# A change to a kernel

A Trainium2 kernel in Tile. Each change is traced through the code before it is run; then its result is given, and at the end why.

## The inputs

From the reference program:

~~~python
D_MODEL = 1024
BATCH = 1
SEQ = 2048
DEPTH = 1
CHUNK = 64
MEM_LEN = 256
FOX_HEADS = 8
FOX_HEAD_DIM = 64
FOX_WIDTH = FOX_HEADS * FOX_HEAD_DIM
POOL_WIDTH = D_MODEL - FOX_WIDTH
POOL_WINDOWS = (2, 4, 8, 16)
POOL_GROUPS = len(POOL_WINDOWS)
POOL_GROUP_DIM = POOL_WIDTH // POOL_GROUPS
IN_COLS = 3 * FOX_WIDTH + POOL_WIDTH + FOX_HEADS
MEM_HEADS = 4
MEM_HEAD_DIM = 128
MEM_WIDTH = MEM_HEADS * MEM_HEAD_DIM
D_FF = ((-(-8 * D_MODEL // 3) + 255) // 256) * 256
Q_BLOCK = 128
EPS = 1e-6
kernel_name = "fox_pool_hybrid_encoder"
_drawn_inputs = setup_inputs
def setup_inputs(seed: int = 0) -> dict:
    key = jax.random.key(seed)
    ks = jax.random.split(key, 24)
    f32 = jnp.float32
    D = D_MODEL
    def nrm(k, shape, fan_in):
        return jax.random.normal(k, shape, f32) * (fan_in ** -0.5)
    def gain(k, shape):
        return 1.0 + 0.05 * jax.random.normal(k, shape, f32)
    return {
        "x": jax.random.normal(ks[0], (BATCH, SEQ, D), f32),
        "mem": jax.random.normal(ks[1], (BATCH, MEM_LEN, D), f32),
        "g_mix": gain(ks[2], (DEPTH, D)),
        "w_in": nrm(ks[3], (DEPTH, D, IN_COLS), D),
        "b_forget": 3.0 + 0.5 * jax.random.normal(ks[4], (DEPTH, FOX_HEADS), f32),
        "g_q_fox": gain(ks[5], (DEPTH, FOX_HEAD_DIM)),
        "g_k_fox": gain(ks[6], (DEPTH, FOX_HEAD_DIM)),
        "w_pool": nrm(ks[7], (DEPTH, POOL_GROUPS, POOL_GROUP_DIM, POOL_GROUP_DIM), POOL_GROUP_DIM),
        "pool_scale": gain(ks[8], (DEPTH, POOL_WIDTH)),
        "w_out": nrm(ks[9], (DEPTH, D, D), D),
        "g_mem_q": gain(ks[10], (DEPTH, D)),
        "g_mem_kv": gain(ks[11], (DEPTH, D)),
        "w_mem_q": nrm(ks[12], (DEPTH, D, MEM_WIDTH), D),
        "w_mem_kv": nrm(ks[13], (DEPTH, D, 2 * MEM_WIDTH), D),
        "g_q_mem": gain(ks[14], (DEPTH, MEM_HEAD_DIM)),
        "g_k_mem": gain(ks[15], (DEPTH, MEM_HEAD_DIM)),
        "w_mem_out": nrm(ks[16], (DEPTH, MEM_WIDTH, D), MEM_WIDTH),
        "g_ffn": gain(ks[17], (DEPTH, D)),
        "w_gate_up": nrm(ks[18], (DEPTH, D, 2 * D_FF), D),
        "w_down": nrm(ks[19], (DEPTH, D_FF, D), D_FF),
    }
def setup_inputs(seed=0):
    import zlib
    import numpy as np
    out = dict(_drawn_inputs(seed))
    spreads = {}
    factors = {'g_q_fox': 6.075,
     'g_k_fox': 5.966,
     'g_mem_q': 8.0,
     'g_mem_kv': 8.0,
     'g_q_mem': 8.0,
     'g_k_mem': 8.0,
     'g_ffn': 8.0}
    for name, (base, spread) in spreads.items():
        noise = np.random.default_rng([zlib.crc32(name.encode()), seed]).standard_normal(out[name].shape)
        drawn = base * np.exp(spread * noise) if base else spread * noise
        out[name] = __import__('jax').numpy.asarray(drawn.astype(out[name].dtype))
    for name, factor in factors.items():
        out[name] = (out[name] * factor).astype(out[name].dtype)
    return out
~~~

## The kernel

This version passes the check below. Parts that the changes do not touch are left out, as marked.

~~~python
from contextlib import ExitStack
import concourse.bass as bass
import concourse.tile as tile
from concourse import mybir
from concourse.masks import make_identity
from concourse._compat import with_exitstack
F32 = mybir.dt.float32
F32R = mybir.dt.float32r
AF = mybir.ActivationFunctionType
ALU = mybir.AluOpType
AX = mybir.AxisListType
PSUM = bass.MemoryType.PSUM
DRAM = bass.MemoryType.DRAM
P = 128
S = 2048
D = 1024
KD = D // P
NT = S // P
H = 8
DH = 64
FOXW = H * DH
POOLW = D - FOXW
NG = 4
MEM = 256
MH = 4
MW = MH * P
FF = 2816
NF = FF // P
EPS = 1e-6
BIG = 3.0e38
QKVF = 3 * FOXW + H
ZB = QKVF // 4
@with_exitstack
def block_kernel(ctx: ExitStack, tc: tile.TileContext, x, xT, memT, cols, rows, w_qkvf, w_p, w_pool, w_out,
                 w_mem_q, w_mem_kv, w_mem_out, w_gu, w_down, g_ffn_row, out):
    nc = tc.nc
    EN = mybir.EngineType
    in_order = lambda *more: tc.manual_schedule(engines={EN.PE, *more})
    act, dve, pool, pe, sp = nc.scalar, nc.vector, nc.gpsimd, nc.tensor, nc.sync
    def opened(stack, name, bufs=1, **kw):
# ... lines 41 to 46 stand in the diff
        (sh, sl), (mh, ml) = st, mv
        pe.matmul(ps, lhsT=sh, rhs=mh, start=first, stop=False, skip_group_check=goes_on)
        pe.matmul(ps, lhsT=sh, rhs=ml, start=False, stop=False, skip_group_check=goes_on)
        pe.matmul(ps, lhsT=sl, rhs=mh, start=False, stop=last, skip_group_check=goes_on)
    def rsqrt(outp, ms, inv_n=None):
        if inv_n is not None:
            pool.tensor_scalar(out=ms, in0=ms, scalar1=inv_n, scalar2=EPS, op0=ALU.mult, op1=ALU.add)
        else:
            pool.tensor_scalar(out=ms, in0=ms, scalar1=EPS, scalar2=None, op0=ALU.add)
        n = ms.shape[-1]
        pool.tensor_tensor(out=outp, in0=ms, in1=mhalf[:, :n], op=ALU.pow)
    cst = opened(ctx, "cst")
    dr = opened(ctx, "dr", space=DRAM)
    colt = cst.tile([P, 32], F32, name="colt")
    sp.dma_start(colt[:], cols)
    rowt = cst.tile([P, 200], F32, name="rowt")
    g_mix, g_mem_q, g_mem_kv = (colt[:, 8 * i:8 * i + 8] for i in range(3))
    pscale, gq_mem, gk_mem = colt[:, 24:28], colt[:, 28:29], colt[:, 29:30]
    gqf, gkf, bfor = rowt[:, 0:64], rowt[:, 64:128], rowt[:, 128:136]
    pinv = rowt[:, 136:200].rearrange("p (g t) -> p g t", g=NG)
    ident = cst.tile([P, P], F32, name="ident")
    make_identity(nc, ident[:])
    ones = cst.tile([P, P], F32, name="ones")
    pool.memset(ones[:], 1.0)
    gffn = cst.tile([P, KD], F32, name="gffn")
    mhalf = cst.tile([P, 16], F32, name="mhalf")
    pool.memset(mhalf[:], -0.5)
    gqs = cst.tile([P, 2, DH], F32, name="gqs")
    identr = cst.tile([P, P], F32R, name="identr")
    gqm = cst.tile([P, 1], F32, name="gqm")
    def more_constants():
        dve.tensor_copy(identr[:], ident[:])
        dve.tensor_scalar(out=gqs[:, 0, :], in0=gqf, scalar1=-(DH ** -0.5), scalar2=None, op0=ALU.mult)
        dve.tensor_copy(gqs[:, 1, :], gkf)
        dve.tensor_scalar(out=gqm[:], in0=gq_mem, scalar1=P ** -0.5, scalar2=None, op0=ALU.mult)
    rstd = cst.tile([P, NT], F32, name="rstd")
    fl = cst.tile([P, H, NT], F32, name="fl")
    qkT = [dr.tile([4, P, S], F32, name=f"qkT{n}") for n in range(2 * H // 4)]
    vd = dr.tile([H, P, NT, P], F32, name="vd")
    cd = dr.tile([P, P], F32, name="cd")
    ld = [dr.tile([P, 4], F32, name=f"ld{n}") for n in range(4 * H)]
    mkvd = dr.tile([4, P, 1024], F32, name="mkvd")
    catT = [dr.tile([FOXW, 512], F32, name=f"catT{n}") for n in range(4)]
    h1d = [dr.tile([P, D], F32, name=f"h1d{n}") for n in range(NT)]
    h2d = [dr.tile([P, D], F32, name=f"h2d{n}") for n in range(NT)]
    xTk = xT.rearrange("(k p) t -> p k t", p=P)
    B = 256
    hps = ExitStack()
    hpa = opened(hps, "hpa")
    def slab(n, pl=None, dt=F32):
        n = ("qs", "kh", "kl", "cb")[n]
        return (pl or hpa).tile([P, S], dt, tag=n, name=n, bufs=1)
    xstack, lstack = ExitStack(), ExitStack()
    zp = opened(lstack, "zp")
    xp = opened(xstack, "xp", side="right")
    class Slots:
        def __init__(self, pl, shape, name, n):
            self.pl, self.shape, self.name = pl, shape, name
            self.free = list(range(n))
        def take(self, dt):
            n = self.free.pop(0)
            return n, self.pl.tile(self.shape, dt, tag=f"{self.name}{n}", name=f"{self.name}{n}", bufs=1)
    xsl = Slots(xp, [P, 2, B], "xl", 9)
    xlow = []
    def x_load(b, src=xTk, qs=range(4)):
        while len(xlow) > 4:
            xsl.free.append(xlow.pop(0))
        tiles = []
        for q in qs:
            n, raw = xsl.take(F32)
            sp.dma_start(raw[:], src[:, 2 * q:2 * q + 2, b * B:(b + 1) * B])
            tiles.append((n, raw))
        return tiles
    def x_split(tiles, part=None, qs=range(4)):
        for q in qs:
# ... lines 122 to 124 left out
            if part is not None:
                sq = xp.tile([P, 2, B], F32, tag="xsq", name="xsq", bufs=2)[:] if q else part
                act.activation(sq, raw[:], AF.Square, scale=1.0 / 32.0)
                if q:
                    pool.tensor_tensor(out=part, in0=part, in1=sq, op=ALU.add)
            m, lo = xsl.take(F32R)
            sub_hi(lo[:], raw[:], hi[:])
            xsl.free.append(n)
            xlow.append(m)
            tiles[q] = hi, lo
    def x_part(tiles, k):
        return tuple(t_[:, k % 2] for t_ in tiles[k // 2])
    def x_parts(tiles):
        return tuple(zip(*(x_part(tiles, k) for k in range(KD))))
    def split_gain(hi, lo, raw, gain):
        act.activation(hi, raw, AF.Copy, scale=gain)
        dve.scalar_tensor_tensor(out=lo, in0=raw, scalar=gain, in1=f(hi), op0=ALU.mult, op1=ALU.subtract)
    def split(hi, lo, raw, gain=None, eng=None):
        if gain is None:
            act.copy(hi, raw)
            sub_hi(lo, raw, hi, eng)
        else:
            split_gain(hi, lo, raw, gain)
# ... lines 148 to 152 left out
    with ExitStack() as c0:
# ... lines 154 to 177 left out
        def load_kv(k):
            wk[k] = w_in_hi(k, F32)[:, :2 * MW]
            sp.dma_start(wk[k], w_mem_kv[k * P:(k + 1) * P, :])
        def split_kv(k):
            t_ = slab(k % 3, dt=F32R)
            hi, lo = t_[:, :2 * MW], t_[:, 2 * MW:]
            w_ = MW if k == 0 else 2 * MW
            for c in range(0, 2 * MW, w_):
                split(hi[:, c:c + w_], lo[:, c:c + w_], wk[k][:, c:c + w_], g_mem_kv[:, k:k + 1])
            return hi, lo
        def load_w_in(k):
            n, raw = wsl.take(F32) if k < KD - 1 else (None, slab(3))
            w_raw[k] = n, raw[:, :QKVF]
            sp.dma_start(w_raw[k][1], w_qkvf[k * P:(k + 1) * P, :])
        def split_w_in(k):
# ... lines 193 to 195 left out
            split(whi[k][:], wlo[k][:], raw, g_mix[:, k:k + 1])
            wsl.free.append(n)
# ... lines 198 to 209 left out
        for k in range(KD):
# ... lines 211 to 213 left out
            elif k < 4:
                x_split(mt, mpart[:], (k,))
            wh, wl = split_kv(k)
            if k == 0:
                act.activation(mpart[:], raw[:], AF.Square, scale=1.0 / 32.0)
# ... lines 219 to 221 left out
            for m in range(2):
                ms_ = slice(m * P, (m + 1) * P)
                for a in range(2):
                    as_ = slice(a * MW, (a + 1) * MW)
# ... lines 226 to 228 left out
            if k == 1:
                sp.dma_start(rowt[:], rows.partition_broadcast(P))
# ... lines 231 to 242 left out
        sp.dma_start(gffn[:], g_ffn_row.rearrange("(k p) -> p k", p=P))
        mks_ = [slab(n, dt=F32R)[:].rearrange("p (a c) -> p a c", a=2) for n in (2, 0)]
        mkv = [t_[:, a] for t_ in mks_ for a in range(2)]
        mkh, mkl = (t_.rearrange("p (h m) -> p h m", h=MH) for t_ in mkv[:2])
        mvh, mvl = (t_.rearrange("p (m c) -> p m c", m=2) for t_ in mkv[2:])
        mks, msk = ([zp.tile([P, MH, P], F32, tag="st", name="mks", bufs=4) for _ in range(2)] for _ in range(2))
        for m in range(2):
            act.activation(mks[m][:].rearrange("p h d -> p (h d)"), kv[m][0][:], AF.Copy, scale=mr[:, m:m + 1])
            split_gain(mvh[:, m], mvl[:, m], kv[m][1][:], mr[:, m:m + 1])
        for n in range(2, 4):
            sp.dma_start(mkvd[n], f(mkv[n]))
# ... lines 254 to 263 left out
        def mem_keys():
            for m in range(2):
                tp = tpp.tile([P, MH, P], F32, tag="tp", name="tp", bufs=3)
                for h in range(MH):
                    pe.transpose(tp[:, h], mks[m][:, h], ident[:])
                ms_ = slice(m * P, (m + 1) * P)
                split_gain(mkh[:, :, ms_], mkl[:, :, ms_], tp[:], gk_mem)
            for n in range(2):
                sp.dma_start(mkvd[n], f(mkv[n]))
        with ExitStack() as c1:
            zpp = opened(xstack, "zpp", space=PSUM)
            def project(i, j, hs, ls, ns, k_outer=False):
                zps = {n: zpp.tile([P, ZB], F32, tag="z", name="zps", bufs=4) for n in ns}
                ts = slice(j * P, (j + 1) * P)
                for k, n in ([(k, n) for k in range(KD) for n in ns] if k_outer else [(k, n) for n in ns for k in range(KD)]):
                    sl = slice(n * ZB, (n + 1) * ZB)
                    mm3(zps[n][:], (hs[k][:, ts], ls[k][:, ts]), (whi[k][:, sl], wlo[k][:, sl]), k == 0, k == KD - 1)
                return zps
            def scaled(i, zps):
                z = slab(i % 2)
                for n in zps:
                    act.activation(z[:, n * ZB:(n + 1) * ZB], zps[n][:], AF.Copy, scale=rstd[:, i:i + 1])
# ... lines 286 to 292 left out
            def normed_heads(i, z):
                vq = slab(3)
                vr = vq[:, :1024].bitcast(F32R).rearrange("p (h a d) -> p h a d", h=H, a=2)
                zv = z[:, 1024:1536].rearrange("p (h d) -> p h d", h=H)
                act.copy(vr[:, :, 0, :], zv)
                sub_hi(vr[:, :, 1, :], zv, vr[:, :, 0, :])
                sp.dma_start(vd[:, :, i, :].rearrange("h p c -> p h c"), vq[:, :1024].rearrange("p (h c) -> p h c", h=H))
# ... lines 300 to 302 left out
                act.activation(qn, z[:, :1024], AF.Square, scale=0.125)
                ms = zp.tile([P, 2 * H], F32, tag="zms", name="zms", bufs=2)
                dve.tensor_reduce(out=ms[:], in_=qf, axis=AX.X, op=ALU.add)
                rq = zp.tile([P, 2 * H], F32, tag="zrq", name="zrq", bufs=2)
                rsqrt(rq[:], ms[:])
                return z, qn, rq
            def gained_heads(z, qn, rq):
                qf = qn.rearrange("p (h d) -> p h d", d=DH)
                qa = qn.rearrange("p (a h d) -> p a h d", a=2, h=H)
                dve.tensor_tensor(out=qf, in0=z[:, :1024].rearrange("p (h d) -> p h d", d=DH),
                                  in1=rq[:].unsqueeze(2).to_broadcast([P, 2 * H, DH]), op=ALU.mult)
                dve.tensor_tensor(out=qa, in0=qa, in1=gqs[:].unsqueeze(2).to_broadcast([P, 2, H, DH]),
                                   op=ALU.mult)
            def head_parts(z, qn, rq):
                qf = qn.rearrange("p (h d) -> p h d", d=DH)
                zr = slab(2, dt=F32R)[:].rearrange("p (h a d) -> p h a d", h=2 * H, a=2)
# ... lines 319 to 324 left out
            def to_heads(i, zr, qs):
                for q in qs:
                    st = zp.tile([P, 4, P], F32, tag="st", name="st", bufs=4)
                    tp = tpp.tile([P, 4, P], F32, tag="tp", name="tp", bufs=3)
                    for e in range(4):
                        pe.transpose(tp[:, e, :].bitcast(F32R),
                                     zr[:, 4 * q + e].rearrange("p a d -> p (a d)"), identr[:])
                    act.copy(st[:], tp[:])
                    sp.dma_start(qkT[q][:, :, i * P:(i + 1) * P].rearrange("h p t -> p h t"), st[:])
# ... lines 334 to 343 left out
            def load_w_p(k):
# ... lines 345 to 350 left out
                sp.dma_start(w_raw[k], w_p[k * P:(k + 1) * P, :])
            def split_w_p(k):
                split(wph[k][:], wpl[k][:], w_raw[k], g_mix[:, k:k + 1])
            def stat_diag(b):
                diag = xp.tile([P, 2, B], F32, tag="xsq", name="diag", bufs=2)[:, 0].rearrange("p (j t) -> p j t", j=2)
                for j in range(2):
                    dve.tensor_scalar(out=diag[:, j], in0=ident[:], scalar1=rstd[:, 2 * b + j:2 * b + j + 1],
# ... lines 358 to 378 left out
            def cumulated():
                HN = H * NT
# ... lines 381 to 387 left out
                act.activation(e[:], e[:], AF.Exp)
                act.activation(e[:], e[:], AF.Ln, bias=ones[:, 0:1], scale=1.0)
                dve.tensor_tensor(out=e[:], in0=mn[:], in1=e[:], op=ALU.subtract)
                yield
                tots = pt.tile([P, H, NT], F32, name="tots")
                car = pt.tile([P, H, NT], F32, name="car")
# ... lines 394 to 405 left out
                pe.transpose(ctp[:], e[:], ident[:])
                dve.tensor_copy(mn[:], ctp[:])
                sp.dma_start(cd[:], mn[:])
# ... lines 409 to 412 left out
            for b in range(NB):
                hs, ls = x_parts(xt)
                for j in range(2):
# ... lines 416 to 418 left out
                    elif b < NPRE:
                        put_w_p(wp, b)
                        load_w_p(b)
                    elif b == NB - 1:
# ... lines 423 to 450 left out
                    elif b < NPRE:
# ... lines 452 to 468 left out
            sp.dma_start(raw_pool[:], w_pool.rearrange("g c d -> c g d"))
            x_split(xt, qs=range(2))
            wop_raw = []
            for g in range(NG):
                wop_raw.append(pt.tile([P, D], F32, tag="xr", name="wr", bufs=4))
                sp.dma_start(wop_raw[g][:], w_out[FOXW + g * P:FOXW + (g + 1) * P, :])
# ... lines 475 to 479 left out
    cdr = cd[:].rearrange("(h i) t -> h (i t)", h=H)
    def load_values(h):
        v = hp.tile([P, NT, P], F32R, tag="v", name="v", bufs=2)
        sp.dma_start(f(v[:]), vd[h])
        return v
    def load_head(h, pl, queue=sp):
        qs, kh, kl = (slab(n, pl, F32R) for n in range(3))
        cb = slab(3, pl)
# ... lines 488 to 491 left out
        queue.dma_start(cb[:], cdr[h].partition_broadcast(P))
        return qs, kh, kl, cb
    with xstack:
        def split_part(pl, raw, name):
            hi = pl.tile([P, 512], F32R, name=name + "h")
            lo = pl.tile([P, 512], F32R, name=name + "l")
            split(hi[:], lo[:], raw)
            return hi, lo
        wpool = split_part(wp2, raw_pool[:].rearrange("p a c -> p (a c)"), "wpool")
        wph2, wpl2 = (t_[:].rearrange("p (g d) -> p g d", g=NG) for t_ in wpool)
# ... lines 502 to 537 left out
        def out_pool(b, poh, pol):
            for j in range(2):
                i = 2 * b + j
                ts = slice(j * P, (j + 1) * P)
                if b < NB - 1:
                    xr = pt.tile([P, D], F32, tag="xr", name="xr", bufs=4)[:]
                    sp.dma_start(xr, x[i * P:(i + 1) * P, :])
                else:
                    xr = x_last[:, j]
                for a in range(2):
                    ps = tpp.tile([P, 512], F32, tag="tp", name="oo", bufs=3)
                    for g in range(NG):
                        mm3(ps[:], (poh[:, g, ts], pol[:, g, ts]), (wop[g, a][0][:], wop[g, a][1][:]),
                            g == 0, g == NG - 1)
                    as_ = slice(a * 512, (a + 1) * 512)
                    dve.tensor_tensor(out=xr[:, as_], in0=ps[:], in1=xr[:, as_], op=ALU.add)
                (pool if b < NB - 1 else sp).dma_start(h1d[i][:], xr)
        with in_order():
            mixed, mxs, pos, wop = {}, {}, {}, {}
            for n in range(NB + 3):
                if 0 < n < NB:
                    hs, ls = nxt
                    zs = [zpp.tile([P, 2, B], F32, tag="z", name="zp", bufs=4) for _ in range(2)]
                    project_p(hs, ls, zs, range(KD), range(2))
                    if n == 1:
                        to_heads(NT - 1, zr, range(4))
                    if n + 1 < NB:
                        rbp = stat_bcast(diag)
                    project_p(hs, ls, zs, range(KD), range(2, 4))
                    if n + 1 < NB:
                        xt = x_load(n + 1)
                        x_split(xt)
                    pT = columns(n, zs, rb, pT)
                    if n + 1 < NB:
                        rb = stat_rows(rbp)
                    if n <= 3:
                        next(cum)
                if n + 1 < NB:
                    nxt = x_parts(xt)
                if n == 5:
                    head0 = load_head(0, hpa)
                if n == NB:
                    lstack.close()
                    hp = opened(hps, "hp")
                    x_last = hp.tile([P, 2, D], F32, tag="v", name="xr", bufs=2)
                    sp.dma_start(x_last[:], x[(NT - 2) * P:, :].rearrange("(j p) c -> p j c", p=P))
                    v0 = load_values(0)
                if n - 3 >= 0:
                    out_pool(n - 3, *pos.pop(n - 3))
                if 0 <= n - 2 < NB:
                    pos[n - 2] = pooled(*mxs.pop(n - 2))
                if 0 <= n - 1 < NB:
                    mxs[n - 1] = mixed_parts(mixed.pop(n - 1))
                if n == 0:
                    rb = stat_rows(stat_bcast(stat_diag(1)))
                if n + 2 < NB:
                    diag = stat_diag(n + 2)
                if n < NB:
                    mixed[n] = windows(n, pT)
                if n == 1:
                    for a in range(2):
                        for g in range(NG):
                            wop[g, a] = split_part(wq_, wop_raw[g][:, a * 512:(a + 1) * 512], f"wop{g}{a}")
    LEAD, LAG = 22, 3
    EX, X2, INV = 7, 2, 2
    BACK, SCALE = 22, 12
    SHARE = 8
    rest, last_parts = [], []
    hpb = opened(hps, "hpb")
    wof, wq, cats = {}, {}, {}
    def load_cat(i):
        c = (wdp.tile([P, NT, P], F32R, tag="wd", name="v", bufs=1) if i == 1 else
             hp.tile([P, NT, P], F32R, tag="v", name="v", bufs=2))
        cats[i] = c[:, :NG], c[:, NG:2 * NG], f(c[:, 2 * NG:3 * NG])
        sp.dma_start(cats[i][2], catT[i // 4][:, i % 4 * P:(i % 4 + 1) * P].rearrange("(k p) t -> p k t", p=P))
    def split_cat(i):
        hi, lo, raw = cats[i]
        dve.tensor_copy(hi, raw)
        sub_hi(lo, raw, hi)
    with ExitStack() as c0:
        spool = opened(c0, "spool")
        tpool = opened(c0, "tpool")
        sps = opened(c0, "sps", space=PSUM)
        tps = opened(c0, "tps", space=PSUM)
        aps = opened(c0, "aps", space=PSUM)
        due = []
        def later(n, fn):
            due.append([n, fn])
        def tick():
            for e_ in due:
                e_[0] -= 1
# ... lines 629 to 645 stand in the diff
                                   compare_op=ALU.is_ge, fill=BIG, base=q * P, channel_multiplier=1)
                mx = tpool.tile([P, 5], F32, tag="mx", name="mx", bufs=8)
                for c in range(b + 1):
                    w = min(512, n - 512 * c)
                    wn = max(256, w)
                    cs = slice(512 * c, 512 * c + w)
                    ps = sps.tile([P, 512], F32, tag="s", name="sps", bufs=3)
# ... lines 653 to 659 stand in the diff
                        if b:
# ... lines 661 to 669 stand in the diff
                    yield True
            later(EX + X2 + INV, lambda: inverse(unit))
        def inverse(unit):
            h, b = unit["u"]
            l = unit["l"]
            li = tpool.tile([P, 4], F32, tag="li", name="li", bufs=8)
            pool.tensor_tensor(out=li[:], in0=l[:, :, 0], in1=l[:, :, 1], op=ALU.add)
            dve.reciprocal(li[:], li[:])
            sp.dma_start(ld[4 * h + b], li[:])
            later(BACK, lambda: inverse_back(unit))
        def inverse_back(unit):
            h, b = unit["u"]
            unit["lb"] = lbs = tpool.tile([DH, 512], F32, tag="lbs", name="lbs", bufs=3)
            sp.dma_start(lbs[:], ld[4 * h + b].rearrange("t q -> (t q)").partition_broadcast(DH))
        def finish(unit, acc):
            h, b = unit["u"]
            fo = tpool.tile([DH, 512], F32, tag="fo", name="fo", bufs=3)
            act.copy(fo[:], acc[DH:, :])
            dve.tensor_tensor(out=fo[:], in0=acc[:DH, :], in1=fo[:], op=ALU.add)
            later(SCALE, lambda: scale(unit, fo))
        def scale(unit, fo):
            h, b = unit["u"]
            pool.tensor_tensor(out=fo[:].rearrange("p (q t) -> p q t", q=4), in0=fo[:].rearrange("p (q t) -> p q t", q=4),
                               in1=unit["lb"][:].rearrange("p (t q) -> p q t", q=4), op=ALU.mult)
            pool.dma_start(catT[b][h * DH:(h + 1) * DH, :], fo[:])
        nchunk = [0]
        def value_items(unit):
            h, b = unit["u"]
            v = unit["head"][4]
            nk = 4 * (b + 1)
            acc = aps.tile([P, 512], F32, tag="acc", name="acc", bufs=2)
            wait = []
            state = dict(n=0)
            def weighted(j, qa, ph, pl):
                for pm in (ph, pl):
                    state["n"] += 1
                    pe.matmul(acc[:, qa * P:], lhsT=v[:, j, :], rhs=pm[:, qa * P:], start=state["n"] == 1,
                              stop=state["n"] == 2 * nk)
            def step(flush=False):
                for e_ in list(wait):
                    e_[0] -= 1
                    if e_[0] < 0 or flush:
# ... lines 712 to 722 stand in the diff
                    for t_ in (ph, pl):
                        pool.memset(f(t_[:, qa * P:q0 * P]), 0.0)
                sl = slice(q0 * P, 512)
                nchunk[0] += 1
                lag = LAG
                if nchunk[0] % SHARE == 0 and 0 < j < nk - 4 and not (h == H - 1 and b >= 2):
                    lag += 2
                    pf = tpool.tile([P, 512], F32, tag="pf", name="pf", bufs=2)
                    act.copy(pf[:], tp[:])
                    pool.tensor_tensor(out=ph[:], in0=pf[:], in1=ones[:, 0:1].to_broadcast([P, 512]), op=ALU.mult)
                    sub_hi(pl[:], pf[:], ph[:], pool)
                else:
                    act.copy(ph[:, sl], tp[:, sl])
                    sub_hi(pl[:, sl], tp[:, sl], ph[:, sl])
# ... lines 737 to 742 stand in the diff
            later(2, drain)
        heads = {0: (*head0, v0)}
        units = [dict(u=(h, b)) for h in range(H) for b in range(NT // 4)]
        def halves(pl):
            t_ = [slab(n, pl, F32R) for n in range(4)]
            return [(t_[n // 4][:, n % 4 * 512:(n % 4 + 1) * 512], t_[2 + n // 4][:, n % 4 * 512:(n % 4 + 1) * 512])
                        for n in range(8)]
        def load_w_of():
            parts = halves(hpa)
            for n, (hi, lo) in enumerate(parts):
# ... lines 753 to 768 stand in the diff
                    if c < 3:
                        v = raw[:, n % 2 * 512:(n % 2 + 1) * 512]
                    else:
                        t_ = hp.tile([P, 512], F32, tag="cm", name="wqc", bufs=3)
                        sp.dma_start(t_[:], w_mem_q[n * P:(n + 1) * P, :])
                        v = t_[:]
                    job = lambda hi=hi, lo=lo, n=n, v=v: split(hi, lo, v, g_mem_q[:, n:n + 1])
                    if n < 4:
                        later(6 + 4 * n, job)
                    else:
                        (rest if c < 3 else last_parts).append(job)
        def all_scores():
            for un in units:
                h, b = un["u"]
                if b == 1 and h + 1 < H:
# ... lines 784 to 791 stand in the diff
            later(4, lambda: split_cat(0))
            load_w_q()
        def all_values():
            for un in units:
                yield from value_items(un)
        with in_order(EN.DVE, EN.Activation):
            sg, vg = all_scores(), all_values()
            lead, more = 0, True
            while True:
                if more and lead < LEAD:
                    n = next(sg, None)
                    more = n is not None
                    lead += more
                else:
                    n = next(vg, None)
                    if n is None:
                        break
                    lead -= 1
                tick()
            while due:
                tick()
            for job in rest:
                job()
    def turn(bank, src, n, hi, lo, gain=None):
        for q in range(0, n, 4):
            tp = bank()
            for e_ in range(4):
                pe.transpose(tp[:, e_], src[:, q + e_], ident[:])
            if gain is None:
                act.copy(hi(q), tp[:])
                sub_hi(lo(q), tp[:], hi(q))
            else:
                act.activation(hi(q), tp[:], AF.Copy, scale=gain)
                dve.scalar_tensor_tensor(out=lo(q), in0=tp[:], scalar=gain, in1=f(hi(q)), op0=ALU.mult,
                                         op1=ALU.subtract)
    FT = 512
    hTd = [dr.tile([KD, P, FT], F32, name=f"hTd{n}") for n in range(S // FT)]
    actd = [[dr.tile([P, FT], F32, name=f"act{t}b{n}") for n in range(S // FT)] for t in range(NF)]
    SLABS = ("x11", "x12", "s2", "s1")
    NK = NF // 2
    wsum = [{f"t{n}": dr.tile([P, FT], F32, name=f"wt{n}k{k}") for n in range(1, 5)} for k in range(NK)]
    act_sum = [[{f"s{n}": dr.tile([P, FT], F32, name=f"as{n}k{k}p{p_}") for n in range(1, 5)} for k in range(NK)]
               for p_ in range(2)]
    late_d = {op: [dr.tile([P, FT], F32, name=f"{op}d{j}") for j in range(4)] for op in ("s3", "s4")}
    ops = {}
    def slab_op(op):
        n = SLABS.index(op)
        hi, lo = (slab(2 * (n % 2) + c, (hpa, hpb)[n // 2], F32R) for c in range(2))
        ops[op] = [(hi[:, j * FT:(j + 1) * FT], lo[:, j * FT:(j + 1) * FT]) for j in range(4)]
    def token_ops(ps_, j, raw, names, eng=dve):
        x11, x12, x21, x22 = raw
        for n, x_ in enumerate(raw):
            sp.dma_start(x_, hTd[2 * ps_ + n // 2][j + 4 * (n % 2)])
        tt = lambda o, p_, q_, op, e_=dve: e_.tensor_tensor(out=o, in0=p_, in1=q_, op=op)
        def put(nm, v):
            if nm in names:
                split(*ops[nm][j], v)
            elif nm in late_d:
                pool.dma_start(late_d[nm][j][:], v)
        put("x11", x11)
        put("x12", x12)
        put("x22", x22)
        tt(x22, x21, x22, ALU.add)
        tt(x21, x11, x21, ALU.subtract, eng)
        yield
        tt(x11, x22, x11, ALU.subtract)
        put("s2", x11)
        put("s1", x22)
        put("s3", x21)
        tt(x12, x12, x11, ALU.subtract, eng)
        put("s4", x12)
        yield
    LATE = 4
    def turn_normed(i, q, hn, tp, st):
        for e_ in range(4):
            pe.transpose(tp[:, e_], hn[:, e_ * P:(e_ + 1) * P], ident[:])
        dve.tensor_tensor(out=st[:], in0=tp[:], in1=gffn[:, q:q + 4].unsqueeze(2).to_broadcast([P, 4, P]), op=ALU.mult)
# ... lines 869 to 873 left out
    def word_pair():
        if not places:
            places.extend(range(8))
        t_ = pair_place(places.pop(0))
        return t_[:, 0], t_[:, 1]
    def weights_raw(t, pl, tag):
        raw = pl.tile([P, KD, 2, P], F32, tag=tag, name="graw", bufs=2 if tag == "v" else 1)
        sp.dma_start(raw[:], w_gu[t].rearrange("p (k a c) -> p k a c", k=KD, a=2))
        return raw
    def weight_ops(raw):
        b = {(kh, a): raw[:, 4 * kh:4 * kh + 4, a] for kh in range(2) for a in range(2)}
        quad = lambda v: v.rearrange("p (k c) -> p k c", k=4)
        sum_ = lambda n: quad(hp.tile([P, FT], F32, tag="cm", name=n, bufs=3)[:])
        w = {}
        def put(nm, v):
            w[nm] = hi, lo = word_pair()
            split(quad(hi), quad(lo), v)
# ... lines 891 to 910 left out
    with ExitStack() as c0:
# ... lines 912 to 916 left out
        def h1t(i):
            h1 = h1p.tile([P, D], F32, tag="h1", name="h1", bufs=6)
            sp.dma_start(h1[:], h1d[i][:])
# ... lines 920 to 927 left out
        def out_fox(i, a):
            h1, (hi, lo, _) = h1s[i], cats[i]
            ps = bigp.tile([P, 512], F32, tag="mm", name="mmps", bufs=2)
            for g in range(NG):
                mm3(ps[:], (hi[:, g], lo[:, g]), wof[g, a], g == 0, g == NG - 1)
            as_ = slice(a * 512, (a + 1) * 512)
            dve.tensor_tensor(out=h1[:, as_], in0=ps[:], in1=h1[:, as_], op=ALU.add)
        def transposed(src, n, hi, lo, gain=None, tag="tp"):
            turn(lambda: bigp.tile([P, 4, P], F32, tag=tag, name="tp2", bufs=2), src, n, hi, lo, gain)
        def query(h1):
            junk = ptp.tile([P, D], F32, tag="pm", name="junk", bufs=2)
            ms = tk.tile([P, 1], F32, tag="hms", name="hms", bufs=2)
            act.activation(junk[:], h1[:], AF.Square, scale=1.0 / 32.0, accum_out=ms[:])
# ... lines 941 to 947 left out
        def query_norm(r, hTh, hTl):
            ps = bigp.tile([P, 512], F32, tag="mm", name="mmps", bufs=2)
            for k in range(KD):
                mm3(ps[:], (hTh[:, k], hTl[:, k]), wq[k], k == 0, k == KD - 1)
            mq = hp.tile([P, MH, P], F32, tag="cm", name="mq", bufs=3)
            act.activation(mq[:].rearrange("p h d -> p (h d)"), ps[:], AF.Copy, scale=r[:])
            sq = hp.tile([P, MH, P], F32, tag="cm", name="mqsq", bufs=3)
# ... lines 955 to 966 left out
        def softmax(mqh, mql, late):
# ... lines 968 to 970 left out
            ng = tk.tile([P, MH], F32, tag="ng4", name="ng4", bufs=2)
            dve.tensor_reduce(out=ng[:], in_=sc[:], axis=AX.X, op=ALU.max, negate=True)
            pm = ptp.tile([P, MH, MEM], F32, tag="pm", name="pm", bufs=2)
            l4 = tk.tile([P, MH], F32, tag="l4", name="l4", bufs=2)
            for h in range(MH):
                act.activation(pm[:, h], sc[:, h], AF.Exp, bias=ng[:, h:h + 1], scale=1.0, accum_out=l4[:, h:h + 1])
# ... lines 977 to 980 left out
        def weights_tm(pm, pTh, pTl, j):
            ts = slice(j * P, (j + 1) * P)
            transposed(pm[:].rearrange("p h (m t) -> p (h m) t", m=2), 2 * MH,
                       lambda q: pTh[:].rearrange("p h m t -> p (h m) t")[:, q:q + 4, ts],
                       lambda q: pTl[:].rearrange("p h m t -> p (h m) t")[:, q:q + 4, ts], tag="mo" if j else "tp")
        def mem_values(pTh, pTl):
            moh, mol = (pair_place(n)[:].rearrange("p a (h t) -> p (a h) t", t=B) for n in (5, 6))
            for h2 in range(2):
                mo = bigp.tile([P, 2, B], F32, tag="mo", name="mops", bufs=2)
                for e_ in range(2):
                    h = 2 * h2 + e_
                    hs_ = slice(h * P, (h + 1) * P)
# ... lines 993 to 997 left out
        def mem_out(i, h1, mo, a):
            ts = slice((i % 2) * P, (i % 2 + 1) * P)
            as_ = slice(a * 512, (a + 1) * 512)
            ps = bigp.tile([P, 512], F32, tag="mm", name="mmps", bufs=2)
            for k in range(MH):
                mm3(ps[:], (mo[0][:, k, ts], mo[1][:, k, ts]), (wm[k, a][0][:], wm[k, a][1][:]),
                    k == 0, k == MH - 1)
            dve.tensor_tensor(out=h1[:, as_], in0=ps[:], in1=h1[:, as_], op=ALU.add)
            if a == 1:
# ... lines 1007 to 1011 left out
                act.activation(hn[:], h1[:], AF.Square, scale=1.0 / 32.0, accum_out=ms[:])
                r = tk.tile([P, 1], F32, tag="fr", name="fr", bufs=2)
                rsqrt(r[:], ms[:])
                act.activation(hn[:], h1[:], AF.Copy, scale=r[:])
                hns[i] = hn
        hns = {}
        def ffn_turn(i):
            hn = hns.pop(i)
            own = h1p.tile([P, KD, P], F32, tag="h1", name="hst", bufs=6) if i == NT - 5 else None
            for q in range(0, KD, 4):
                turn_normed(i, q, hn[:, q * P:(q + 4) * P], bigp.tile([P, 4, P], F32, tag="tp", name="tp2", bufs=2),
                            own[:, q:q + 4] if own is not None else hp.tile([P, 4, P], F32, tag="cm", name="hst", bufs=3))
# ... lines 1024 to 1028 left out
        with in_order(EN.SP):
# ... lines 1030 to 1040 left out
            mkh, mkl = (t_.rearrange("p (h m) -> p h m", h=MH) for t_ in mkv[:2])
            mvh, mvl = (t_.rearrange("p (m c) -> p m c", m=2) for t_ in mkv[2:])
            wm = {}
            for n in range(NT + 1):
# ... lines 1045 to 1055 left out
                if n < 2:
                    for e_ in range(2 * n, 2 * n + 2):
                        sp.dma_start(f(mkv[e_]), mkvd[e_])
                elif n < 4:
                    for h in range(2 * n - 4, 2 * n - 2):
                        for a in range(2):
                            wm[h, a] = hi, lo = [w4.tile([P, 512], F32R, name=f"wm{h}{a}{c}") for c in "hl"]
                            raw = hp.tile([P, 512], F32, tag="cm", name="wmr", bufs=3)
                            sp.dma_start(raw[:], w_mem_out[h * P:(h + 1) * P, a * 512:(a + 1) * 512])
                            split(hi[:], lo[:], raw[:])
# ... lines 1066 to 1088 left out
                elif i < NT:
# ... lines 1090 to 1094 left out
                elif i < NT:
# ... lines 1096 to 1113 left out
    with hps, ExitStack() as c0:
        fb = opened(c0, "ffb")
        fps = opened(c0, "fps", space=PSUM)
        last_pair.append(fb)
        temp = lambda n: fb.tile([P, FT], F32, tag="t", name=n, bufs=14)[:]
        bank = lambda n: fps.tile([P, FT], F32, tag=f"bk{n}", name=f"bk{n}", bufs=1)[:]
        OPS = ("x11", "x12", "s2", "s1", "s3", "s4", "x22")
# ... lines 1121 to 1124 left out
        def load_late(op):
            late_raw[op] = [temp("xr") for _ in range(4)]
            for j in range(4):
                sp.dma_start(late_raw[op][j], hTd[1][j + 4] if op == "x22" else late_d[op][j][:])
        def put_late(op):
            for j in range(4):
                split(*ops[op][j], late_raw[op][j])
        late_raw = {}
        def late_tile(i):
            halves = [temp("h2") for _ in range(2)]
            ms = fb.tile([P, 2], F32, tag="fms", name="fms", bufs=2)
            for a, hv in enumerate(halves):
                sp.dma_start(hv, h2d[i][:, a * FT:(a + 1) * FT])
                act.activation(bank(6 + a), hv, AF.Square, scale=1.0 / 32.0, accum_out=ms[:, a:a + 1])
# ... lines 1139 to 1141 left out
            for hv in halves:
                act.activation(hv, hv, AF.Copy, scale=r[:])
# ... lines 1144 to 1159 left out
        def load_down(k):
            down_raw[k] = raw = wdp.tile([P, 4, FT], F32, tag="wd", name="wdr", bufs=1)
            for c in range(2):
                sp.dma_start(raw[:, 2 * c:2 * c + 2],
                             w_down[:, (2 * k + c) * P:(2 * k + c + 1) * P, :].rearrange("a p c -> p a c"))
        def act_sums(ps_, k, blocks, names):
            to = lambda nm: act_sum[ps_][k][nm]
            for nm in names:
                p_, q_, op = dict(s3=("a11", "a21", ALU.subtract), s1=("a21", "a22", ALU.add),
                                  s2=("s1", "a11", ALU.subtract), s4=("a12", "s2", ALU.subtract))[nm]
# ... lines 1170 to 1172 left out
        def product(ps, wop, xop, first):
            for j in range(4):
                cs = slice(j * P, (j + 1) * P)
                mm3(ps, (wop[0][:, cs], wop[1][:, cs]), ops_now[xop][j], first and j == 0, j == 3, not first)
        def gate_up(ps_, between, follow, head, turned=0):
            prev = None
            blocks = {}
            for t in range(NF + 1):
                cur = None
                if t < NF:
# ... lines 1183 to 1187 left out
                    a, b, c = (bank(3 * ((t + turned) % 2) + n) for n in range(3))
                    cur = dict(t=t, w=w, a=a, b=b)
                    product(a, w["b11"], "x11", True)
                    s1 = temp("s1")
                    act.copy(s1, a)
# ... lines 1193 to 1196 left out
                if prev:
# ... lines 1198 to 1204 left out
                    if odd:
                        act_sums(ps_, k, blocks, ("s1", "s2"))
                if cur:
                    product(c, w["b21"], "x12", True)
                    dve.tensor_tensor(out=s1, in0=c, in1=s1, op=ALU.add)
                    act.activation(s1, s1, AF.Silu)
                    cur["s1"] = s1
                else:
                    next(follow)
                if prev:
                    product(prev["b"], prev["w"]["b22"], "s4", False)
                    dve.tensor_tensor(out=prev["s2"], in0=prev["b"], in1=prev["s2"], op=ALU.add)
                    dve.tensor_tensor(out=prev["s2"], in0=prev["s2"], in1=prev["s1"], op=ALU.mult)
# ... lines 1218 to 1220 left out
                if cur:
# ... lines 1222 to 1226 left out
                    product(b, w["t1"], "s1", True)
# ... lines 1228 to 1232 left out
        def down(ps_, between):
# ... lines 1234 to 1238 left out
            products = ((ad(0, 0), wd(0, 0), X, True, "11"), (ad(0, 1), wd(0, 1), Y, True, "11"),
                        (as_("s2"), ws("t2"), X, False, "12"), (as_("s1"), ws("t1"), Y, True, "22"),
# ... lines 1241 to 1244 left out
            for n, (xs, wsrc, banks, begins, to) in enumerate(products):
                ps = [bank(m) for m in banks] if begins else held[banks]
                if begins:
                    held = {**(held if n else {}), banks: ps}
                last = n == len(products) - 1
                place = lambda j: (slice((4 * (2 * ps_ + int(to[0]) - 1) + j) * P, (4 * (2 * ps_ + int(to[0]) - 1) + j + 1) * P),
                                   slice((int(to[1]) - 1) * FT, int(to[1]) * FT))
                def part(j, k, x, w):
                    mm3(ps[j], (x[0][:, j * P:(j + 1) * P], x[1][:, j * P:(j + 1) * P]), w,
                        begins and k == 0, k == NK - 1, not begins)
                def residual(j):
                    o = temp("o")
                    rows_, cs = place(j)
                    sp.dma_start(o, h2d[rows_.start // P][:, cs])
                    return o
                def take(j, fresh):
                    o = outs[to][j]
                    dve.tensor_tensor(out=o, in0=ps[j], in1=o, op=ALU.add)
                    if not fresh or to == "21":
                        rows_, cs = place(j)
                        pool.dma_start(out[rows_, cs], o)
                fresh = to not in outs
                kept = {}
                for k in range(NK):
# ... lines 1269 to 1274 left out
                    sp.dma_start(raw[:, m], xs(k))
                    sp.dma_start(raw[:, m + 1], wsrc(k))
                    split(*x, raw[:, m])
                    split(*w, raw[:, m + 1])
# ... lines 1279 to 1294 left out
        with in_order(EN.SP):
# ... lines 1296 to 1300 left out
            for n in range(LATE):
                early[4 + 2 * n, 1] = [lambda n=n: turns.update({n: late_tile(NT - LATE + n)})]
                for a in range(2):
                    early.setdefault((5 + 2 * n + a, 1 - a), []).append(lambda n=n, a=a: turns[n](a))
            for k in range(NK):
                early.setdefault((2 * k, 1), []).append(lambda k=k: load_down(k))
                early.setdefault((2 * k + 1, 1), []).append(lambda k=k: down_sums(k))
# ... lines 1308 to 1321 left out
def _laid_out(inp):
# ... lines 1323 to 1334 left out
    rows = [a["g_q_fox"][0], a["g_k_fox"][0], a["b_forget"][0], pinv.reshape(-1)]
    arr = {
        "x": a["x"][0], "xT": a["x"][0].T, "memT": a["mem"][0].T,
        "cols": np.concatenate(cols, axis=1), "rows": np.concatenate(rows),
        "w_qkvf": np.concatenate([w_in[:, :3 * FOXW], w_in[:, 3 * FOXW + POOLW:]], axis=1),
        "w_p": w_in[:, 3 * FOXW:3 * FOXW + POOLW],
        "w_pool": a["w_pool"][0], "w_out": a["w_out"][0], "w_mem_q": a["w_mem_q"][0],
# ... lines 1342 to 1347 left out
def kernel(**inputs):
# ... lines 1349 to 1352 left out
    for name, a in _laid_out(inputs).items():
        arrays[f"in_{name}_dram"] = a
        args.append(nc.dram_tensor(f"in_{name}_dram", a.shape, mybir.dt.from_np(a.dtype), kind="ExternalInput").ap())
    args.append(nc.dram_tensor("out_0_dram", (S, D), F32, kind="ExternalOutput").ap())
# ... lines 1357 to 1360 left out
~~~

## The check

Each version is built for the chip and then run in the instruction-level simulator with its race detector on. The run must end, and the outputs must be finite and agree with the reference within bounds. A version can fail by a data race, a semaphore race, a deadlock, NaN or inf, wrong values, a read of memory that it has not written, or a refusal by the build. The simulator fills memory that was never written with NaN and refuses most reads of bytes that still belong to an earlier tile. Tile gives a tile its slot at its first write; tiles of one tag take their slots in the order in which the code first writes them, while other ready work may be reordered; a deadlock over slots is found when the kernel is built. The race detector takes semaphore waits and drains, with what follows from them, as order. Queue order serves between TensorE's matmuls and transposes, except in the row-tile case below; on another engine it does not order a compute instruction's write after an earlier compute instruction's read, whatever the distance. It also counts as data races, when nothing orders them, two engines on one PSUM bank and 32-partition quadrant, reads included; two matmuls from different row tiles of one tiling mode into one bank and quadrant; and two Pool instructions in which different Q7 cores both read or both write the same 16 partitions, the cores being counted from each operand's start partition. A wait on an engine's compute instruction covers its earlier compute instructions. Most reads of SBUF or PSUM bytes last written under another tensor's name are refused, padding included.

## Change 1, to the kernel above

~~~diff
--- before.py
+++ after.py
@@ -41,6 +41,8 @@
         return stack.enter_context(tc.tile_pool(name=name, bufs=bufs, reuse_waits="tile", **kw))
     def f(ap):
         return ap.bitcast(F32)
+    def turned(out, src):
+        pe.transpose(out.bitcast(F32R), src, identr[:])
     def sub_hi(lo, src, hi, eng=None):
         (eng or dve).tensor_tensor(out=lo, in0=src, in1=f(hi), op=ALU.subtract)
     def mm3(ps, st, mv, first, last, goes_on=False):
@@ -629,17 +631,23 @@
             for e_ in [e_ for e_ in due if e_[0] <= 0]:
                 due.remove(e_)
                 e_[1]()
+        def row_tile(b, q, g, dt):
+            n = f"s{b}q{q}g{g}"
+            w_ = min(1024, 512 * (b + 1) - 1024 * g)
+            t_ = spool.tile([P, w_ + 2], dt, tag=n, name=n, bufs=1)
+            if dt == F32R:
+                pool.memset(f(t_[:, w_:]), 0.0)
+            return t_[:, :w_]
         def score_items(unit):
             h, b = unit["u"]
             qs, kh, kl, cb, v = unit["head"]
             unit["l"] = l = tpool.tile([P, 4, 2], F32, tag="l", name="l", bufs=4)
             pool.memset(l[:], 0.0)
-            unit["rows"] = []
+            unit["exps"] = [0, 0]
             for q in range(4):
                 i = 4 * b + q
                 n = (i + 1) * P
-                s = spool.tile([P, 512 * (b + 1)], F32, tag=f"s{b}", name=f"s{b}", bufs=4)
-                unit["rows"].append(s)
+                s = [row_tile(b, q, g, F32) for g in range(b // 2 + 1)]
                 cm = hp.tile([P, 512], F32, tag="cm", name="cm", bufs=3)
                 w_ = (q + 1) * P
                 pool.affine_select(out=cm[:, :w_], in_=cb[:, 512 * b:512 * b + w_], pattern=[[-1, w_]],
@@ -653,7 +661,7 @@
                     for a, kk in enumerate((kh, kl)):
                         pe.matmul(ps[:, :wn], lhsT=qs[:, i * P:(i + 1) * P], rhs=kk[:, 512 * c:512 * c + wn],
                                   start=(a == 0), stop=(a == 1))
-                    dve.tensor_tensor_reduce(out=s[:, cs], in0=ps[:, :w], in1=(cm[:, :w] if c == b else cb[:, cs]),
+                    dve.tensor_tensor_reduce(out=s[c // 2][:, 512 * (c % 2):512 * (c % 2) + w], in0=ps[:, :w], in1=(cm[:, :w] if c == b else cb[:, cs]),
                                              scale=1.0, scalar=BIG, op0=ALU.add, op1=ALU.min, accum_out=mx[:, c:c + 1])
                     if c == b:
                         ng = mx[:, 4:5] if b else mx[:, 0:1]
@@ -661,9 +669,9 @@
                             later(3, lambda mx=mx, ng=ng: dve.tensor_reduce(out=ng, in_=mx[:, :b + 1], axis=AX.X,
                                                                              op=ALU.min))
                         def expo(s=s, l=l, q=q, ng=ng, n=n, g=0):
-                            w2 = min(1024, n - 1024 * g)
-                            sl = slice(1024 * g, 1024 * g + w2)
-                            act.activation(s[:, sl], s[:, sl], AF.Exp, bias=ng, scale=-1.0, accum_out=l[:, q, g:g + 1])
+                            v_ = s[g][:, :min(1024, n - 1024 * g)]
+                            act.activation(v_, v_, AF.Exp, bias=ng, scale=-1.0, accum_out=l[:, q, g:g + 1])
+                            unit["exps"][g] += 1
                         later(EX, expo)
                         if n > 1024:
                             later(EX + X2, lambda expo=expo: expo(g=1))
@@ -712,11 +720,14 @@
                         wait.remove(e_)
                         weighted(*e_[1])
             for j in range(nk):
+                if j % 8 == 0:
+                    assert unit["exps"][j // 8] == 4
+                    rows = [row_tile(b, q, j // 8, F32R) for q in range(4)]
                 q0 = max(0, j - 4 * b)
                 qa = min(q0, 2)
                 tp = tps.tile([P, 512], F32, tag="tp", name="tp", bufs=3)
                 for q in range(q0, 4):
-                    pe.transpose(tp[:, q * P:(q + 1) * P], unit["rows"][q][:, j * P:(j + 1) * P], ident[:])
+                    turned(tp[:, q * P:(q + 1) * P], rows[q][:, j % 8 * P:(j % 8 + 1) * P])
                 ph = tpool.tile([P, 512], F32R, tag="ph", name="ph", bufs=5)
                 pl = tpool.tile([P, 512], F32R, tag="pl", name="pl", bufs=5)
                 if qa < q0:
@@ -737,6 +748,8 @@
                 wait.append([lag, (j, qa, ph, pl)])
                 step()
                 yield True
+            if (h, b) == (H - 1, 0):
+                load_w_of()
             def drain():
                 step(True)
                 finish(unit, acc)
@@ -753,16 +766,16 @@
                 wof[n // 2, n % 2] = hi, lo
                 def load(n=n, hi=hi, lo=lo):
                     g, a = n // 2, n % 2
-                    raw = spool.tile([P, 512], F32, tag="s0", name="wofr", bufs=4)
-                    sp.dma_start(raw[:], w_out[g * P:(g + 1) * P, a * 512:(a + 1) * 512])
-                    later(14, lambda: split(hi, lo, raw[:], eng=pool))
-                later(14 + 4 * n, load)
+                    raw = row_tile(0, n % 4, 0, F32)
+                    sp.dma_start(raw, w_out[g * P:(g + 1) * P, a * 512:(a + 1) * 512])
+                    later(13, lambda: split(hi, lo, raw, eng=pool))
+                later(1 + 4 * n, load)
         def load_w_q():
             parts = halves(hpb)
             for c in range(4):
                 if c < 3:
-                    raw = spool.tile([P, 1024], F32, tag="s1", name="wqr", bufs=4)
-                    sp.dma_start(raw[:].rearrange("p (k c) -> p k c", k=2),
+                    raw = row_tile(1, c, 0, F32)
+                    sp.dma_start(raw.rearrange("p (k c) -> p k c", k=2),
                                  w_mem_q[c * 2 * P:(c + 1) * 2 * P, :].rearrange("(k p) c -> p k c", p=P))
                 for n in range(2 * c, 2 * c + 2):
                     wq[n] = hi, lo = parts[n]
@@ -784,8 +797,6 @@
                     heads[h + 1] = load_head(h + 1, (hpa, hpb)[(h + 1) % 2])
                 if b == 3 and h + 1 < H:
                     heads[h + 1] += (load_values(h + 1),)
-                elif h + 1 == H and b == 2:
-                    load_w_of()
                 un["head"] = heads[h]
                 yield from score_items(un)
             load_cat(0)
~~~

### Trace

1. The diff, hunk by hunk.
- Hunk 1 adds `turned`, a PE transpose with an F32R view of the PSUM output and `identr`.
- Hunk 2 adds `row_tile`. Tag `s{b}` with 4 buffers becomes tags `s{b}q{q}g{g}` with `bufs=1`, width `w_ + 2`. An F32R tile gets a Pool memset of its last two columns. `unit["rows"]` gives way to the counter `unit["exps"]`.
- Hunk 3 points the `tensor_tensor_reduce` output at `s[c // 2]`, column `512 * (c % 2)`.
- Hunk 4 makes `expo` work in place on `s[g]` and count itself.
- Hunk 5, in `value_items`, asserts the count, creates new F32R tiles `rows` under the same tags, and transposes from them into `tp`.
- Hunk 6 calls `load_w_of()` after the value loop of unit (7, 0).
- Hunk 7 stages `w_out` in `row_tile(0, n % 4, 0, F32)` with new delays 1 + 4n and 13, and `w_mem_q` in `row_tile(1, c, 0, F32)`.
- Hunk 8 removes the old call of `load_w_of()`.

2. Shapes and indices of the score rows. `w_ = min(1024, 512 * (b + 1) - 1024 * g)` gives 512 for b = 0, 1024 for b = 1, 1024 and 512 for b = 2, 1024 and 1024 for b = 3. For b = 2, c = 2 the write goes to `s[1][:, 0:w]` with w at most 512, inside 512. For b = 3, q = 3, c = 3 it goes to `s[1][:, 512:1024]`. `expo` with g = 1 and b = 2, q = 0 has n = 1152 and covers 128 columns, exactly those written by chunk c = 2. All indices are in bounds.

3. Space. Per q the old rows held 512 + 1024 + 1536 + 2048 = 5120 words. The new six tiles hold the same plus 2 words each. With padding that is at most a few hundred bytes to a few KiB over 24 tiles; the pool totals of the kernel are left out, so the sum cannot be formed.

4. Does the assertion `unit["exps"][j // 8] == 4` hold when the kernel is traced? A unit yields 4(b + 1) score items and 4(b + 1) value items, 40 of each per head. The first 22 ticks are all scores; then value item m falls on tick 23 + 2(m − 1), with score item m + 21 already traced. Score item k above 22 falls on tick 2(k − 22) + 22.
- Unit (0, 0): the last score item is 4, its `expo` fires by tick 11; the first value item is at tick 23.
- Unit (0, 1): last score item 12, `expo` near tick 19; first value item m = 5 at tick 31.
- Unit (0, 2): last score item 24 at tick 26, g = 0 near 33, g = 1 near 35; first value item m = 13 at tick 47.
- Unit (0, 3): last score item 40 at tick 58, `later(EX, expo)` counts down from that tick and fires at the end of tick 64; first value item m = 25 at tick 71. For g = 1 the call fires near 66, and j = 8 is m = 33 at tick 87.
- For b = 2 and 3 every q has `n > 1024`, so g = 1 counts to 4.
- Head 7: scores end at item 320, tick 618, with 298 values traced. Values then run one per tick; unit (7, 3) starts at m = 305, tick 625 or 626 (the exhausted `next(sg)` costs one tick). The last `expo` with g = 0 fires at the end of tick 624, before either.
The assertion holds on every unit, narrowly on the last.

5. Slots. Tag `s0q0g0` sees the F32 tile of unit (0, 0), then the F32R tile of its values, then the F32 tile of unit (1, 0). The F32 tile is touched only by the reduce and by `expo`, both traced before the F32R tile, as step 4 shows. It can be released, and the memset that first writes the F32R tile takes the single slot after it. Unit (1, 0) starts at score item 41, tick 60, while the values of (0, 0) ended at tick 29. For b = 3: unit (1, 3) starts at item 65, tick 108; the values of (0, 3) end at m = 40, tick 101. No slot waits on a later instruction.

6. Who writes the bytes that the new transposes read? `rows = [row_tile(b, q, j // 8, F32R) for q in range(4)]` calls `spool.tile` again, so each entry is a new tile, separate from the F32 tile that `score_items` filled. Its only write is `pool.memset(f(t_[:, w_:]), 0.0)`, columns `w_` and `w_ + 1`. The function returns `t_[:, :w_]`, which excludes those columns. For unit (0, 0), j = 0, q = 0, `turned(tp[:, 0:128], rows[0][:, 0:128])` reads columns 0 to 127 of the F32R tile of tag `s0q0g0`. No instruction writes those columns through this tile. The bytes in that slot were last written by `act.activation(v_, v_, AF.Exp, ...)` through the earlier F32 tile. Can the shared string `name=n` close this? Both tiles carry the name `s0q0g0`, but they are two allocations of one slot, and the rule refuses a read of bytes that still belong to an earlier tile. The memset serves to claim the slot and hands over only the two tail columns. The first transpose of the value phase therefore reads another tile's data, on every schedule.

7. Is order kept at that read? The memset waits for the release of the F32 tile, which follows `expo`. The transpose reads columns disjoint from the memset, so whether Tile draws an edge between them is not settled by the printed lines; the Trainium skill does not say. A missing edge would make a race possible at the same instruction, while the stale read is certain either way.

8. Legality of `turned`. The form `pe.transpose(out.bitcast(F32R), src, identr[:])` has an SBUF source, a PSUM output and 4-byte elements throughout. The Trainium skill, "PSUM — Partial Sum Buffer", allows a transpose to write its input dtype uncast, and the write is 4 bytes wide. Each output is 128 columns inside one bank. The memset goes through an F32 view in SBUF, which Pool may write. `identr` is filled in `more_constants`, whose call is left out. A builder check on the producer of an F32R operand cannot be judged from the printed lines.

9. Neighbours on Pool. Each new memset is full-partition from partition 0, so every core writes its own 16 partitions, on a tile that no other Pool instruction touches. No cross-core conflict arises.

10. The weight staging. `load_w_of()` now runs after the last value item of (7, 0), m = 284, tick 589, so the `s0` tags are free. Loads n and n + 4 share a tag and lie 16 ticks apart; the split of load n comes 13 ticks after it, before the reuse. `halves(hpa)` replaces the slabs of head 6, whose scores ended at item 280, and head 7 sits in `hpb`. `load_w_q()` runs when scores end, with 298 values traced; unit (7, 1) ended at m = 292, so the `s1` tags are free. These F32 tiles are written by their DMA over all returned columns before the split reads them. Both hunks are sound.

11. Weighing. The assertion, the indices, the slot order and the staging all close. A refusal over space or over the F32R source is possible but rests on nothing printed. The fault of step 6 is certain and is met at the first `turned` of unit (0, 0); the race of step 7 is only possible. The forecast is that the build succeeds and the simulator stops at that transpose with a read of bytes that still belong to the earlier F32 tile.

Verdict before the run: it reads memory that it has not written, or goes out of bounds (chance of passing: 7 in 100).

### Result

The version failed with a data race.

~~~text
RaceCondition: Single-core race (core 0)
READ(s3q3g0_11975) without proper synchronization with prior op WRITE(s3q3g0_11801) which is Activation instruction #903, but this READ is only synchronized with Activation instructions through #900.
Prior Instruction I-11955 : ACT Activation out=[dt.float32@s3q3g0_11801_set:[[1026, 128], [1, 1024]], dt.float32@l_11537_set+6:[[8, 128], [1, 1]]] in=[dt.float32@s3q3g0_11801_set:[[1026, 128], [1, 1024]], dt.float32@mx_11807_set+4:[[5, 128], [1, 1]], -1, 0] func=ActivationFunctionType.Exp  update:S[Activation_49]++1
Current Instruction I-11981 :  PE Matmult out=[dt.float32r@tp_11977_set+384:[[512, 128], [1, 128]]] in=[dt.float32r@identr_74_set:[[128, 128], [1, 128]], dt.float32r@s3q3g0_11975_set:[[1026, 128], [1, 128]]] start_tensor_calc=True stop_tensor_calc=True is_transpose=True tile_size=(128, 128) tile_position=(0, 0)  update:S[PE_49]+=6
~~~

## Trying a fix

Step 7 named it: PE I-11981 reads s3q3g0_11975 after Activation #903 wrote s3q3g0_11801, covered only through #900. The memset's tail columns lie outside every `turned` read. PE must wait on that memset, which follows the release; a tail read supplies this for all tags.

~~~diff
--- before.py
+++ after.py
@@ -638,5 +638,5 @@
             if dt == F32R:
                 pool.memset(f(t_[:, w_:]), 0.0)
-            return t_[:, :w_]
+            return t_[:, :w_ + 2] if dt == F32R else t_[:, :w_]
         def score_items(unit):
             h, b = unit["u"]
@@ -727,4 +727,8 @@
                 qa = min(q0, 2)
                 tp = tps.tile([P, 512], F32, tag="tp", name="tp", bufs=3)
+                if j % 8 == 0:
+                    for q in range(4):
+                        wt = rows[q].shape[-1]
+                        pe.matmul(tp[:, q * P:q * P + 2], lhsT=identr[:], rhs=rows[q][:, wt - 2:wt], start=True, stop=True)
                 for q in range(q0, 4):
                     turned(tp[:, q * P:(q + 1) * P], rows[q][:, j % 8 * P:(j % 8 + 1) * P])
~~~

The small matmul reads the two memset columns, so PE waits for Pool, whose memset waits for the old tile's release and thus for `expo`; later transposes follow in the PE queue. At j = 0 and 8 `q0` is 0, so all four blocks are overwritten. No space is added. The remaining risks are the stale read of step 6, which this patch leaves, and a refusal of a two-column F32R matmul. Chance of passing: 62 in 100.

The patched version passed the check.

The run confirms that waiting on the tail memset orders the transposes behind `expo`, and that neither the two-column F32R matmul nor the read of step 6 is refused; the patched version was not run on a chip. This cures the fault. Since all four tail reads precede the first `turned`, row 0's transposes now wait for row 3's Exp too. Placing each read inside the loop over `q` would avoid that only for the first transposes of each group of eight, since the later ones follow row 3's read in the PE queue; this was not run.

## Why change 1 failed

The Trainium skill, "Trainium Architecture — The Big Picture", says that engines run in parallel and synchronize only through semaphores. Before the change the transpose read the very tile that `expo` wrote, so Tile drew that edge itself; a second tile in the same slot loses it. A chip could transpose scores before the Exp lands (not run).

The trace in hindsight. Step 6 saw rightly that the transpose reads bytes written through the earlier tile, which is also how the patched version gets its data. It went wrong in assuming that the simulator refuses this read; the runs do not tell what lets the read through. Step 7's "the stale read is certain either way" and step 11's "The fault of step 6 is certain" rest on that assumption and are false too: the patched version keeps the same read and passes.

Step 7 named the missing edge, between the memset and the transpose, but stopped at "not settled by the printed lines". It did not ask which other ACT wait PE carries. That is likely the reuse of `tp` with `bufs=3`: value item m waits for the ACT copy of item m − 3. In unit (0, 3) the copy of item 22 (tick 65) follows the last g = 0 `expo` (end of tick 64). In unit (7, 3), likely the unit of the message, the copy of item 302 (tick 623) precedes it (end of tick 624). Step 4's "narrowly on the last" was the hint; the assertion proves trace order only.

One count of step 10 needs correcting: `load_w_q()` runs at tick 620, with 299 values traced.

To carry over. When data written through one tile is read through a new tile of the same tag, and the new tile's first write touches other columns, find the semaphore path from the old writer to the reader. Count it on the last trip too, where the pipeline's lead shrinks and incidental waits stop covering it.
